# A change to a kernel

A Trainium2 kernel in raw Bass. Each change is traced through the code before it is run; then its result is given, and at the end why.

## The inputs

From the reference program:

~~~python
D_MODEL = 1024
BATCH = 1
SEQ = 256
DEPTH = 1
ATTN_GROUPS = ((128, 1), (512, 4), (2048, 16))
N_ATTN_GROUPS = len(ATTN_GROUPS)
ATTN_HEADS = 8
ATTN_HEAD_DIM = D_MODEL // 16
ATTN_GROUP_WIDTH = ATTN_HEADS * ATTN_HEAD_DIM
ATTN_QKV_WIDTH = N_ATTN_GROUPS * ATTN_GROUP_WIDTH
RET_HEADS = 4
RET_KEY_DIM = D_MODEL // 8
RET_VALUE_DIM = 2 * RET_KEY_DIM
RET_QK_WIDTH = RET_HEADS * RET_KEY_DIM
RET_V_WIDTH = RET_HEADS * RET_VALUE_DIM
RET_CHUNK = 128
N_BRANCHES = 2
IN_SPLITS = (ATTN_QKV_WIDTH, ATTN_QKV_WIDTH, ATTN_QKV_WIDTH,
             RET_QK_WIDTH, RET_QK_WIDTH, RET_V_WIDTH, RET_V_WIDTH,
             D_MODEL, D_MODEL)
IN_WIDTH = sum(IN_SPLITS)
N_EXPERT_GROUPS = 4
EXPERTS_PER_GROUP = 8
N_EXPERTS = N_EXPERT_GROUPS * EXPERTS_PER_GROUP
TOP_K_IN_GROUP = 2
EXPERT_FF = D_MODEL // 2
EPS = 1e-6
kernel_name = "hybrid_dilated_attn_retention_hmoe_block"
_drawn_inputs = setup_inputs
def setup_inputs(seed: int = 0) -> dict:
    key = jax.random.key(seed)
    ks = jax.random.split(key, 16)
    f32 = jnp.float32
    nrm = lambda k, shape, fan_in: jax.random.normal(k, shape, f32) * (fan_in ** -0.5)
    gain = lambda k, shape: 1.0 + 0.01 * jax.random.normal(k, shape, f32)
    return {
        "x": jax.random.normal(ks[0], (BATCH, SEQ, D_MODEL), f32),
        "g_mix": gain(ks[1], (DEPTH, D_MODEL)),
        "w_in": nrm(ks[2], (DEPTH, D_MODEL, IN_WIDTH), D_MODEL),
        "w_attn_branch": nrm(ks[3], (DEPTH, ATTN_GROUP_WIDTH, D_MODEL), ATTN_GROUP_WIDTH),
        "w_ret_branch": nrm(ks[4], (DEPTH, RET_V_WIDTH, D_MODEL), RET_V_WIDTH),
        "w_out": nrm(ks[5], (DEPTH, D_MODEL, D_MODEL), D_MODEL),
        "g_ffn": gain(ks[6], (DEPTH, D_MODEL)),
        "w_group_router": nrm(ks[7], (DEPTH, D_MODEL, N_EXPERT_GROUPS), D_MODEL),
        "b_group_router": 0.01 * jax.random.normal(ks[8], (DEPTH, N_EXPERT_GROUPS), f32),
        "w_expert_router": nrm(ks[9], (DEPTH, D_MODEL, N_EXPERTS), D_MODEL),
        "b_expert_router": 0.01 * jax.random.normal(ks[10], (DEPTH, N_EXPERTS), f32),
        "w_gate": nrm(ks[11], (DEPTH, N_EXPERTS, D_MODEL, EXPERT_FF), D_MODEL),
        "w_up": nrm(ks[12], (DEPTH, N_EXPERTS, D_MODEL, EXPERT_FF), D_MODEL),
        "w_down": nrm(ks[13], (DEPTH, N_EXPERTS, EXPERT_FF, D_MODEL), EXPERT_FF),
        "g_final": gain(ks[14], (D_MODEL,)),
    }
def setup_inputs(seed=0):
    import zlib
    import numpy as np
    out = dict(_drawn_inputs(seed))
    spreads = {}
    factors = {'b_group_router': 3.907, 'b_expert_router': 8.0, 'g_final': 33.124, 'g_ffn': 3.133}
    for name, (base, spread) in spreads.items():
        noise = np.random.default_rng([zlib.crc32(name.encode()), seed]).standard_normal(out[name].shape)
        drawn = base * np.exp(spread * noise) if base else spread * noise
        out[name] = __import__('jax').numpy.asarray(drawn.astype(out[name].dtype))
    for name, factor in factors.items():
        out[name] = (out[name] * factor).astype(out[name].dtype)
    return out
~~~

## The kernel

This version passes the check below. Parts that the changes do not touch are left out, as marked.

~~~python
from contextlib import ExitStack
import numpy as np
import concourse.bass as bass
from concourse import mybir
ALU = mybir.AluOpType
ACT = mybir.ActivationFunctionType
AX_X = mybir.AxisListType.X
F32 = mybir.dt.float32
F32R = mybir.dt.float32r
I32 = mybir.dt.int32
U32 = mybir.dt.uint32
BF16 = mybir.dt.bfloat16
P = 128
# ... lines 14 to 20 left out
SLOTS = 32
# ... lines 22 to 30 left out
def hybrid_block(nc, x, g_mix, w_in, w_attn, w_ret, w_out, g_ffn, w_router, b_router,
                 w_gate, w_up, w_down, g_final, out):
    T, D = x.shape
    TT = T // P
    KT = D // P
    NG = len(GROUPS)
    AW = HEADS * HEAD_DIM
    RK = D // 8
    RV = 2 * RK
# ... lines 40 to 44 left out
    ROUNDS = T // SLOTS
    PASSES = ROUNDS * NP
    CH = 4
    HALF = D // 2
# ... lines 49 to 69 left out
    with ExitStack() as ctx:
        def sb(name, shape, dt=F32):
            return ctx.enter_context(nc.sbuf_tensor(name, shape, dt))
        def sem(name):
            return ctx.enter_context(nc.semaphore(name))
        ps = ctx.enter_context(nc.psum_tensor("ps", [P, 8, 512], F32))
# ... lines 76 to 83 left out
        xs = store[:, 0:TT * D].rearrange("p (a d) -> p a d", a=TT)
        oAT = nc.alloc_sbuf_tensor_at("oAT", [P, 2, PAIRS, T], F32R, offset=store_at + 4 * TT * D)
        hn_at = -(-nc.sbuf_base // 32) * 32
        hn = sb("hn", [P, TT, KT, P])
        merged_hi = nc.alloc_sbuf_tensor_at("merged_hi", [P, KT, T], F32R, offset=hn_at)
        hT_at = -(-nc.sbuf_base // 32) * 32
        hT = sb("hT", [P, 2, KT, T], F32R)
        hT_slot = nc.alloc_sbuf_tensor_at("hT_slot", [P, 4096], F32, offset=hT_at)
        gain = sb("gain", [P, D])
        ident = sb("ident", [P, P])
        before = sb("before", [P, P], BF16)
# ... lines 95 to 98 left out
        mix_k = sb("mix_k", [P, KT])
# ... lines 100 to 104 left out
        d3_home = nc.alloc_sbuf_tensor_at("d3_home", [P, 2 * D], F32, offset=d3_at)
        AT_CROSS_ODD, AT_SAME, AT_FAR, AT_CROSS_EVEN = 0, 1, 2, 4
        table = bias_t[:, 0:(AT_CROSS_EVEN + 1) * P].rearrange("p (b q) -> p b q", q=P)
        BLOCKS = (((0, 0), (1, 0), (2, 0), (0, 1)), ((0, 0), (0, 1), (1, 1), (2, 1)))
# ... lines 109 to 115 left out
        rstd = sb("rstd", [P, 3, TT])
# ... lines 117 to 124 left out
        def carve(at):
            def take(n):
                at[0] += n
                return work[:, at[0] - n:at[0]]
            return take
        take = carve([0])
        probs = [take(UW) for u in range(4)]
        probsT = [take(UW) for u in range(4)]
        take = carve([0])
        junk = take(D)
        dist_i = take(P).bitcast(I32)
# ... lines 136 to 145 stand in the diff
        vR, swish = (mid[:, a:a + TT * 2 * RV].rearrange("p (a n) -> p a n", a=TT) for a in (0, TT * 2 * RV))
        take = carve([3072])
        oR = take(TT * 2 * RV).rearrange("p (a n) -> p a n", a=TT)
        take = carve([0])
        merged = take(KT * T).rearrange("p (k t) -> p k t", k=KT)
        merged_lo = nc.alloc_sbuf_tensor_at("merged_lo", [P, KT, T], F32R, offset=work_at + 4 * KT * T)
        take = carve([0])
        x2 = take(TT * D).rearrange("p (a d) -> p a d", a=TT)
        h2T = take(KT * T).rearrange("p (k t) -> p k t", k=KT)
        take = carve([0])
        xg = take(KT * P).rearrange("p (k s) -> p k s", k=KT)
        sg = take(FF)
        hid = take(FF)
        onehot = take(TT * P).rearrange("p (a s) -> p a s", a=TT)
        gated = take(TT * P).rearrange("p (a s) -> p a s", a=TT)
        d3_tail = take(2 * D)
        take = carve([0])
        hidT = take(FT * P).rearrange("p (f s) -> p f s", f=FT)
        take = carve([KT * P])
        yS = take(D)
# ... lines 166 to 200 left out
        logitsT = gatedT[:, 0:P]
        started = nc.alloc_sbuf_tensor_at("started", [1, PASSES, NP], F32, offset=wr_at)[:, :, :]
        order_f = gatedT[0:1, 0:PASSES]
        begin_f = gatedT[0:1, PASSES:2 * PASSES]
        res = hn[:, :, :, :].rearrange("p a k q -> p a (k q)")
        s_x = [sem(f"s_x{t}") for t in range(TT)]
        s_gain = sem("s_gain")
        s_wr = sem("s_wr")
# ... lines 209 to 216 stand in the diff
        hi_ready, lo_ready, chunk_used = sem("hi_ready"), sem("lo_ready"), sem("chunk_used")
        gate_loaded, up_loaded = sem("gate_loaded"), sem("up_loaded")
        down_loaded = sem("down_loaded")
        early = sem("early")
        order_chain, order_ready = sem("order_chain"), sem("order_ready")
        first_ready = sem("first_ready")
        s_out = sem("s_out")
        last_down = {f: sem(f"last_down{f}") for f in (1, 2)}
# ... lines 225 to 233 left out
        hT_psum = sem("hT_psum")
        hT_act = sem("hT_act")
        hT_dve = sem("hT_dve")
# ... lines 237 to 273 left out
        GI = D // 256
# ... lines 275 to 281 left out
        W_A, W_R, W_G, W_B = 2 * NG * P, 4 * RV, 2 * 512, D
        def raw(s, n):
            return ring[:, 0, s * RAW:s * RAW + n]
        def parts(s, n, steps, in_place=False):
            both = (high_part[:, s, 0:n], low_part[:, s, 0:n]) if in_place else (split[:, s, 0, 0:n], split[:, s, 1, 0:n])
            return [one.rearrange("p (k n) -> p k n", k=steps) for one in both]
# ... lines 288 to 292 left out
        G_AT, U_AT, D_AT = (3, 4, 5, 10), (7, 0, 1, 2), (8, 9, 6)
        def final_pass(eng):
            return eng.value_load(last_pass[0:1, 0:1], min_val=NP - 1, max_val=PASSES - 1)
        def bank(b, n=512):
            return ps[:, b, 0:n]
        def banks(b, n=1024):
            return ps[:, b:b + 2, :].rearrange("p b n -> p (b n)")[:, 0:n]
        def s_cols(u):
# ... lines 301 to 306 stand in the diff
            for t in range(TT):
                sp.dma_start(xs[:, t, :], x_v[:, t, :]).then_inc(s_x[t], 16)
            def load_quad(Q, piece, after_use=False, fill=(None,) * CH):
                for s in range(CH):
                    if after_use:
                        sp.wait_ge(chunk_used, CH * Q + s + 1 - CH)
                    elif not isinstance(Q, int) or Q > 0:
                        sp.wait_ge(lo_ready, CH * Q + s + 1 - CH)
# ... lines 315 to 332 left out
            def full_rows(view, c):
                def piece(s, m):
                    return raw(s, D), view[:, c + s, :]
# ... lines 336 to 350 left out
            def first_home(at, end):
                sp.dma_start(d3_home[:, at:end], wd_v[3][:, at:end]).then_inc(early, 16)
# ... lines 353 to 363 left out
            def load_whole(p, view, at, js, loaded):
                for j in js:
                    sp.dma_start(slots[at[j]], expert(view, p, j)).then_inc(loaded, 16)
            load_quad(Q_GATE, columns_of(gates_v, 2, 256, 0))
            sp.wait_ge(chunk_used, CH * Q_GATE)
# ... lines 369 to 383 left out
            def load_tail(p):
                sp.dma_start(d3_tail, expert(wd_v, p, 3)[:, 2 * D:4 * D]).then_inc(down_loaded, 16)
            def load_ups_downs(p, done):
# ... lines 387 to 390 left out
                sp.dma_start(d3_home[:, :], expert(wd_v, p, 3)[:, 0:2 * D]).then_inc(down_loaded, 16)
# ... lines 392 to 394 left out
            for s in range(CH):
                sp.wait_ge(chunk_used, CH * (Q_OUT + 1) + s + 1)
# ... lines 397 to 427 left out
            def last_piece(j, at, n_words, loaded):
# ... lines 429 to 432 left out
                sp.dma_start(to, expert(wd_v, q, j)[:, at:at + n_words]).then_inc(loaded, 16)
# ... lines 434 to 440 left out
            for t in range(TT):
                for h in range(2):
                    sp.wait_ge(fin[t], h + 1)
                    cols = slice(h * HALF, (h + 1) * HALF)
                    sp.dma_start(out_v[:, t, cols], res[:, t, cols]).then_inc(s_out, 16)
            sp.wait_ge(s_out, 16 * TT * 2)
        @block.gpsimd
        def _(pool):
# ... lines 449 to 453 left out
            def inv_root(n):
                for t in range(TT):
                    pool.wait_ge(ms_done, TT * n + t + 1)
                    pool.tensor_tensor(out=rstd[:, n, t:t + 1], in0=ms[:, n, t:t + 1], in1=half_neg[:, 0:1],
# ... lines 458 to 481 left out
            for at, n, ahead in ((AT_CROSS_ODD, 2, -1), (AT_CROSS_EVEN, 1, 1)):
                near = table[:, at:at + n, :]
# ... lines 484 to 500 left out
        def _(act):
            act.dma_start(mix_k[:, :], g_mix.rearrange("(p k) -> p k", k=KT)).then_inc(s_mix, 16)
            def high(Q, s, n):
                act.wait_ge(raw_loaded[s], 32 * Q + 32)
                if not isinstance(Q, int) or Q > 0:
                    act.wait_ge(chunk_used, CH * Q + s + 1 - CH)
                high_of = high_part[:, s, 0:n] if is_in_place(Q) else split[:, s, 0, 0:n]
                act.activation(high_of, raw(s, n), ACT.Copy).then_inc(hi_ready, 1)
            for t in range(TT):
                act.wait_ge(s_x[t], 16)
# ... lines 511 to 524 stand in the diff
                for s in range(CH):
                    high(3 * i + 1, s, W_A)
                act.wait_ge(chunk_used, CH * (3 * i + 1))
                act.activation(qT, by_parity(banks(0, NG * T)), ACT.Copy, scale=float(HEAD_DIM) ** -0.5).then_inc(aq_ev, 1)
                for s in range(CH):
                    high(3 * i + 2, s, W_A)
                for u in range(4):
                    act.wait_ge(as_ready, 4 * i + u + 1)
                    act.activation(probs[u], probs[u], ACT.Exp, bias=negmax[:, u:u + 1],
                                   accum_out=den[:, u:u + 1]).then_inc(ap_ready, 1)
                for u in range(2):
                    act.wait_ge(apt_done, 4 * i + u + 1)
                    act.activation(probsT[u], s_cols(u), ACT.Copy).then_inc(apt_act, 1)
# ... lines 538 to 542 left out
                at = slice(i, i + 1) if isinstance(i, int) else bass.ds(i, 1)
                act.activation(oAT[:, 0, at, :].rearrange("p c (q a) -> p c a q", a=TT),
                               bank(4, T).rearrange("p (c a q) -> p c a q", c=1, a=TT), ACT.Copy).then_inc(aoT_hi, 1)
            with act.Fori(0, PAIRS - 1) as i:
                attention(i, W_A)
            attention(PAIRS - 1, W_R)
            def turned_high(i):
                act.wait_ge(roT_done, i + 1)
                act.activation(oRT[:, 0, 4 * i:4 * i + 4, :].rearrange("p a t -> p (a t)"), banks(4),
                               ACT.Copy).then_inc(roT_hi, 1)
            act.wait_ge(age_done, 1)
            for h in range(RET_HEADS):
                act.activation(decay[:, h, :], age[:, :], ACT.Exp,
                               scale=float(np.log1p(-2.0 ** (-5.0 - h)))).then_inc(decay_done, 1)
            for i in range(TWOS):
                for s in range(CH):
                    high(Q_RET + 1 + 3 * i, s, W_R)
                act.wait_ge(chunk_used, CH * (Q_RET + 1 + 3 * i))
                act.activation(qkR.rearrange("p a t -> p (a t)"), banks(0), ACT.Copy).then_inc(rqk_ev, 1)
# ... lines 562 to 571 left out
                act.wait_ge(chunk_used, CH * (Q_RET + 2 + 3 * i))
                act.activation(vR.rearrange("p a t -> p (a t)"), banks(2), ACT.Copy).then_inc(rv_ev, 1)
                for s in range(CH):
                    if s == CH - 1:
                        act.wait_ge(chunk_used, CH * (Q_RET + 3 + 3 * i))
                        act.activation(swish.rearrange("p a t -> p (a t)"), banks(6), ACT.Silu).then_inc(r_swish, 1)
                    high(Q_RET + 3 + 3 * i, s, W_R if i < TWOS - 1 else W_G)
            for q in range(GI):
                for s in range(CH):
                    high(Q_GATE + 1 + q, s, W_G if q < GI - 1 else W_B)
                act.wait_ge(chunk_used, CH * (Q_GATE + 1 + q))
                for a, dst in ((0, gateA), (1, gateR)):
                    act.activation(dst[:, 2 * q:2 * q + 2, :].rearrange("p c t -> p (c t)"), bank(2 * (q % 2) + a),
# ... lines 585 to 590 left out
            for u, (a, e) in enumerate(MERGED):
                high(Q_OUT + u // CH, u % CH, W_B)
                act.wait_ge(b_sum, u + 1)
                act.activation(merged_hi[:, a:e, :], merged[:, a:e, :], ACT.Copy).then_inc(b_hi, 1)
            for s in range(1, CH):
                high(Q_OUT + 1, s, W_B)
            def square_rows(t):
                act.wait_ge(sq_done, TT + t)
                act.wait_ge(x2_ev, 2 * t + 2)
                act.activation(hn[:, t, :, :].rearrange("p k q -> p (k q)"), x2[:, t, :], ACT.Square,
# ... lines 601 to 607 stand in the diff
            for t in range(TT):
                act.wait_ge(rstd_done, TT + t + 1)
                act.activation(hn[:, t, :, :], x2[:, t, :].rearrange("q (p k) -> q k p", k=KT), ACT.Copy,
                               scale=rstd[:, 1, t:t + 1]).then_inc(hn_done, 1)
            for t in range(TT):
                act.wait_ge(d_route, 1)
                act.activation(ra[:, t, 0:N_GROUPS], ra[:, t, 0:N_GROUPS], ACT.Exp,
                               accum_out=r1[:, 2, t:t + 1]).then_inc(gexp, 1)
            act.wait_ge(d_route, 2)
            act.activation(r1[:, 6, :], r1[:, 5, :], ACT.Exp).then_inc(e2exp, 1)
            def one_pass(n):
                act.wait_ge(gate_done, n + 1)
                act.activation(sg, bank(2), ACT.Silu).then_inc(silu_done, 1)
                act.wait_ge(hidT_done, n + 1)
                act.activation(hidT.rearrange("p f s -> p (f s)"), bank(0), ACT.Copy).then_inc(hidT_ev, 1)
                for h in range(2):
                    act.wait_ge(down_done[h], n + 1)
                    act.activation(yS[:, h * HALF:(h + 1) * HALF], bank(2 + h), ACT.Copy).then_inc(yS_ev[h], 1)
# ... lines 626 to 629 left out
            def square_half(h, t):
                ins = act.activation(junk[:, h * HALF:(h + 1) * HALF], bank(4 + 2 * t + h), ACT.Square,
# ... lines 632 to 645 left out
            for h in range(2):
                cols = slice(h * HALF, (h + 1) * HALF)
                act.wait_ge(weighed[0], h + 1)
                act.activation(res[:, 0, cols], res[:, 0, cols], ACT.Copy, scale=rstd[:, 2, 0:1]).then_inc(fin[0], 1)
        @block.vector
        def _(dve):
            link, _n = chain(dve, dve_chain, 0)
            def low(Q, s, n):
                dve.wait_ge(hi_ready, CH * Q + s + 1)
                if is_in_place(Q):
                    dve.tensor_tensor(low_part[:, s, 0:n], raw(s, n), high_part[:, s, 0:n].bitcast(F32),
                                      ALU.subtract).then_inc(lo_ready, 1)
                else:
                    dve.tensor_tensor(split[:, s, 1, 0:n], raw(s, n), split[:, s, 0, 0:n].bitcast(F32),
                                      ALU.subtract).then_inc(lo_ready, 1)
            def permuted(ap):
                return ap.rearrange("q (p k) -> q k p", k=KT)
# ... lines 663 to 669 stand in the diff
                link(dve.tensor_single_scalar(resid_i, dist_i, GROUPS[g][1] - 1, ALU.bitwise_and))
                link(dve.tensor_copy(resid_f, resid_i))
# ... lines 672 to 705 stand in the diff
                for s in range(CH):
                    if s == 2:
                        dve.wait_ge(chunk_used, CH * (3 * i + 2))
                        dve.tensor_copy(kT, by_parity(banks(2, NG * T))).then_inc(ak_ev, 1)
                    low(3 * i + 2, s, W_A)
                def normalise(u):
                    dve.wait_ge(ap_ready, 4 * i + u + 1)
                    dve.reciprocal(rden[:, u:u + 1], den[:, u:u + 1]).then_inc(ap_rden, 1)
                    dve.wait_ge(ap_rden, 4 * i + u + 1)
                    dve.tensor_scalar(probs[u], probs[u], rden[:, u:u + 1], None, ALU.mult).then_inc(ap_norm, 1)
                dve.wait_ge(bias_done, NG)
                for u in range(4):
                    at = (1 - u // 2) * P
                    dve.wait_ge(as_done, 4 * i + u + 1)
                    dve.scalar_tensor_tensor(probs[u], bias_t[:, at:at + UW], slope[:, u % 2:u % 2 + 1], s_cols(u),
                                             ALU.mult, ALU.add).then_inc(as_chain, 1)
# ... lines 722 to 727 left out
                dve.tensor_scalar(slope[:, :], slope[:, :], 2.0 ** (-16.0 / HEADS), None, ALU.mult).then_inc(slope_chain, 1)
                dve.wait_ge(chunk_used, CH * (3 * i + 3))
# ... lines 730 to 733 left out
                for s in range(CH):
                    low(3 * i + 3, s, n_next)
                dve.wait_ge(aoT_hi, i + 1)
                at = slice(i, i + 1) if isinstance(i, int) else bass.ds(i, 1)
                dve.tensor_tensor(oAT[:, 1, at, :].rearrange("p c (q a) -> p c a q", a=TT),
                                  bank(4, T).rearrange("p (c a q) -> p c a q", c=1, a=TT),
                                  oAT[:, 0, at, :].bitcast(F32).rearrange("p c (q a) -> p c a q", a=TT),
                                  ALU.subtract).then_inc(aoT_lo, 1)
                dve.wait_ge(slope_chain, i + 1)
            with dve.Fori(0, PAIRS - 1) as i:
                attention(i, W_A)
            attention(PAIRS - 1, W_R)
            def turned_low(i):
                dve.wait_ge(roT_hi, i + 1)
                tiles = slice(4 * i, 4 * i + 4)
                dve.tensor_tensor(oRT[:, 1, tiles, :].rearrange("p a t -> p (a t)"), banks(4),
                                  oRT[:, 0, tiles, :].bitcast(F32).rearrange("p a t -> p (a t)"),
                                  ALU.subtract).then_inc(roT_lo, 1)
            for i in range(TWOS):
                n_next = W_R if i < TWOS - 1 else W_G
                for s in range(CH):
                    low(Q_RET + 1 + 3 * i, s, W_R)
                if i > 0:
                    turned_low(i - 1)
                for s in range(CH):
                    low(Q_RET + 2 + 3 * i, s, W_R)
# ... lines 760 to 789 left out
                dve.tensor_tensor(oR, oR, swish, ALU.mult).then_inc(r_out, 1)
                low(Q_RET + 3 + 3 * i, 3, n_next)
            for q in range(GI):
                for s in range(CH):
                    low(Q_GATE + 1 + q, s, W_G if q < GI - 1 else W_B)
                if q == 0:
# ... lines 796 to 798 left out
                    dve.tensor_tensor(wr[:, :, :], wr[:, :, :], gain_k[:, :].unsqueeze(2).to_broadcast([P, KT, NR]),
                                      ALU.mult).then_inc(wr_ready, 1)
# ... lines 801 to 803 left out
            for b in range(KT // 2):
                if b < KT // 2 - 1:
                    dve.wait_ge(bA_done, b + 1)
                else:
                    dve.wait_ge(chunk_used, CH * (Q_ATTN + 1))
                dve.tensor_tensor(merged[:, 2 * b:2 * b + 2, :], ps[:, 4 + b, :].rearrange("p (c t) -> p c t", c=2),
                                  gateA[:, 2 * b:2 * b + 2, :], ALU.mult).then_inc(bA_ev, 1)
            for s in range(CH):
                low(Q_WRET + 1, s, W_B)
            dve.wait_ge(bA_ev, KT // 2)
            def weigh_branch(u):
                tiles = slice(*MERGED[u])
# ... lines 816 to 818 left out
                else:
                    dve.wait_ge(chunk_used, CH * (Q_WRET + 2))
                dve.tensor_tensor(gateR[:, tiles, :], ps[:, 0:KT // 2, :].rearrange("p b (c t) -> p (b c) t", c=2)[:, tiles, :],
                                  gateR[:, tiles, :], ALU.mult).then_inc(b_tmp, 1)
            def add_branch(u):
                tiles = slice(*MERGED[u])
                dve.wait_ge(b_tmp, u + 1)
                dve.tensor_tensor(merged[:, tiles, :], merged[:, tiles, :], gateR[:, tiles, :], ALU.add).then_inc(b_sum, 1)
            def merged_low(u):
                tiles = slice(*MERGED[u])
                dve.wait_ge(b_hi, u + 1)
                dve.tensor_tensor(merged_lo[:, tiles, :], merged[:, tiles, :], merged_hi[:, tiles, :].bitcast(F32),
                                  ALU.subtract).then_inc(b_ready, 1)
            low(Q_OUT, 0, W_B)
# ... lines 833 to 837 left out
            low(Q_OUT, 1, W_B)
# ... lines 839 to 841 left out
            low(Q_OUT, 2, W_B)
# ... lines 843 to 845 left out
            low(Q_OUT, 3, W_B)
            merged_low(3)
            low(Q_OUT + 1, 0, W_B)
# ... lines 849 to 851 left out
            for s in range(1, CH):
                low(Q_OUT + 1, s, W_B)
            for t in range(TT):
                for h in range(2):
                    if 2 * t + h < 3:
                        dve.wait_ge(proj_done, 2 * t + h + 1)
                    else:
                        dve.wait_ge(chunk_used, CH * QUADS)
# ... lines 860 to 866 stand in the diff
                dve.wait_ge(sq_done, TT + t + 1)
                dve.tensor_scalar(ms[:, 1, t:t + 1], ss[:, 1, t:t + 1], 1.0 / D, EPS, ALU.mult,
                                  ALU.add).then_inc(ms_done, 1)
            dve.wait_ge(const_ready, 9)
            ids = rev_ids[:, 0:N_GROUPS]
            link(dve.tensor_scalar(ids, ids, -MASKED, None, ALU.mult))
            dve.wait_ge(logitsT_done, 1)
# ... lines 874 to 879 left out
            dve.scalar_tensor_tensor(lg[:, 0, :], lp[:, 0, :], rstd[:, 1, 0:1], br[:, :], ALU.mult, ALU.add)
            link(dve.scalar_tensor_tensor(lg[:, 1, :], lp[:, 1, :], rstd[:, 1, 1:2], br[:, :], ALU.mult, ALU.add))
# ... lines 882 to 884 left out
            for t in range(TT):
                ins = dve.scalar_tensor_tensor(rgb[:, t, :], gl[:, t, :], r1[:, 0, t:t + 1], ids, ALU.is_equal, ALU.mult)
            link(ins)
            link(dve.tensor_reduce(r1[:, 1, :], rgb, AX_X, ALU.max))
            for t in range(TT):
                el_g = lg[:, t, N_GROUPS:NR].rearrange("p (g n) -> p g n", g=N_GROUPS)
                ins = dve.scalar_tensor_tensor(el_g, rgb[:, t, :].unsqueeze(2).to_broadcast([P, N_GROUPS, PER_GROUP]),
                                               r1[:, 1, t:t + 1], el_g, ALU.subtract, ALU.add)
# ... lines 893 to 906 left out
            dve.scalar_tensor_tensor(pos[:, :, :], pp, 1.0, sel[:, :, :], ALU.add, ALU.mult).then_inc(weighted, 1)
# ... lines 908 to 911 left out
            def place_tokens(p, at):
                for t in range(TT):
                    dve.tensor_tensor(onehot[:, t, :].rearrange("p (j s) -> p j s", j=TEAM),
                                      slot_ids[:, bass.ds(at, SLOTS)].unsqueeze(1).to_broadcast([P, TEAM, SLOTS]),
                                      each(pos, t, p), ALU.is_equal).then_inc(P_built, 1)
            def weigh_tokens(p, n):
                dve.wait_ge(P_built, TT * n + TT)
                for t in range(TT):
                    dve.tensor_tensor(gated[:, t, :].rearrange("p (j s) -> p j s", j=TEAM),
                                      onehot[:, t, :].rearrange("p (j s) -> p j s", j=TEAM), each(gate, t, p),
                                      ALU.mult).then_inc(Pg_built, 1)
            def evict_part(u):
                dve.wait_ge(gather_part, u + 1)
                steps = slice(2 * u, 2 * u + 2)
                dve.tensor_tensor(xg[:, steps, :], bank(u % 2, 2 * P).rearrange("p (k s) -> p k s", k=2),
                                  gain_s[:, steps].unsqueeze(2).to_broadcast([P, 2, P]), ALU.mult).then_inc(xg_ev, 1)
            def evict_gather(n):
                for h in range(2):
                    dve.wait_ge(gather_done, 2 * n - 1 + h)
                    steps = slice(4 * h, 4 * h + 4)
                    dve.tensor_tensor(xg[:, steps, :], bank(h).rearrange("p (k s) -> p k s", k=4),
                                      gain_s[:, steps].unsqueeze(2).to_broadcast([P, 4, P]), ALU.mult).then_inc(xg_ev, 1)
            def finish_pass(n):
                dve.wait_ge(silu_done, n + 1)
                dve.wait_ge(up_done, n + 1)
                dve.tensor_tensor(hid, sg, bank(3), ALU.mult).then_inc(hid_ready, 1)
                dve.wait_ge(pgt_done, n + 1)
                dve.tensor_copy(gatedT[:, :], bank(1, T)).then_inc(pgt_ev, 1)
            place_tokens(0, 0)
            dve.tensor_tensor(rga, gl, per_row(0, N_GROUPS), ALU.subtract).then_inc(d_route, 1)
            dve.tensor_tensor(r1[:, 5, :], top[:, :, 1], top[:, :, 0], ALU.subtract).then_inc(d_route, 1)
# ... lines 943 to 958 left out
            dve.tensor_tensor(oh1[:, :, :], choice[:, 0, :, :], per_row(10, E), ALU.mult).then_inc(weighted, 1)
            link(dve.tensor_tensor(r1[:, 11, :], r1[:, 10, :], r1[:, 6, :], ALU.mult))
            link(dve.tensor_tensor(oh2[:, :, :], choice[:, 1, :, :], per_row(11, E), ALU.mult))
# ... lines 962 to 977 left out
            order_link(dve.tensor_tensor(started, started, begins, ALU.mult))
            order_link(dve.tensor_reduce(begin_f, started, AX_X, ALU.max))
            order_link(dve.scalar_tensor_tensor(begin_f, slot_ids[0:1, 0:PASSES], -1.0, begin_f, ALU.add, ALU.subtract))
            dve.tensor_scalar(order[:, 1, :], begin_f, float(SLOTS), None, ALU.mult).then_inc(order_ready, 1)
# ... lines 982 to 984 left out
            with dve.Fori(1, final_pass(dve) + 1) as n:
                p = dve.value_load(order[0:1, 0, bass.ds(n, 1)], min_val=0, max_val=NP - 1)
                at = dve.value_load(order[0:1, 1, bass.ds(n, 1)], min_val=0, max_val=(ROUNDS - 1) * SLOTS)
                place_tokens(p, at)
# ... lines 989 to 991 left out
            def weigh(h, t):
                cols = slice(h * HALF, (h + 1) * HALF)
                dve.tensor_tensor(res[:, t, cols], bank(4 + 2 * t + h), gain[:, cols], ALU.mult).then_inc(weighed[t], 1)
            dve.wait_ge(s_gain, 16)
            for t in range(TT):
                dve.wait_ge(sq_half, t + 1)
                weigh(0, t)
                dve.tensor_scalar(ms[:, 3, t:t + 1], ss[:, 3, t:t + 1], 1.0 / D, EPS, ALU.mult, ALU.add).then_inc(ms_half, 1)
            for t in range(TT):
                dve.wait_ge(ms_half, t + 1)
                dve.wait_ge(sq_done, 2 * TT + t + 1)
                dve.scalar_tensor_tensor(ms[:, 2, t:t + 1], ss[:, 2, t:t + 1], 1.0 / D, ms[:, 3, t:t + 1],
                                         ALU.mult, ALU.add).then_inc(ms_done, 1)
                weigh(1, t)
            dve.wait_ge(rstd_done, 2 * TT + 2)
            for h in range(2):
                cols = slice(h * HALF, (h + 1) * HALF)
                dve.wait_ge(weighed[1], h + 1)
                dve.tensor_scalar(res[:, 1, cols], res[:, 1, cols], rstd[:, 2, 1:2], None, ALU.mult).then_inc(fin[1], 1)
        @block.tensor
        def _(pe):
            def mm(o, l, r, start, stop, shared=False):
                return pe.matmul(o, lhsT=l, rhs=r, start=start, stop=stop, skip_group_check=shared)
            def mm3(o, l, r, start):
                mm(o, l[0], r[0], start, False, True)
                mm(o, l[0], r[1], False, False, True)
# ... lines 1018 to 1031 stand in the diff
                    pe.wait_ge(lo_ready, CH * Q + s + 1)
# ... lines 1033 to 1040 stand in the diff
                            ins = mm3(o, [w[a][:, kk, c * P:(c + 1) * P] for a in range(2)],
                                      [hT[:, a, k, :] for a in range(2)], k == 0 and c % 2 == 0)
                    return ins
                return use
            def rows(outs, own_bank, tokens=lambda t: slice(t * P, (t + 1) * P)):
                def use(s, w, kks=range(2)):
                    for kk in kks:
                        k = 2 * s + kk
                        for t in range(TT):
                            ins = mm3(outs[t], [hT[:, a, k, tokens(t)] for a in range(2)],
                                      [w[a][:, kk, :] for a in range(2)], k == 0 and (own_bank or t == 0))
# ... lines 1052 to 1074 stand in the diff
                pe.wait_ge(lo_ready, CH * (3 * i + 2) + 1)
                values(0, parts(0, W_A, 2), range(1))
                pe.wait_ge(ak_ev, i + 1)
                pe.wait_ge(aoT_lo, i + 1)
                for t in range(TT):
                    for g in range(NG):
                        for j in range(2):
                            dims = slice(j * HEAD_DIM, (j + 1) * HEAD_DIM)
                            o = s_cols(2 * t + j).rearrange("p (b q) -> p b q", q=P)
                            at = BLOCKS[t].index((g, t))
                            if g == 0:
                                ins = mm(o[:, 0:2, :] if t else o[:, 0:4:3, :], qT[dims, g, t, :], kT[dims, g, :, :],
                                         True, True)
                            else:
                                ins = mm(o[:, at, :], qT[dims, g, t, :], kT[dims, g, t, :], True, True)
                            if g == NG - 1:
                                ins.then_inc(as_done, 1)
                values(0, parts(0, W_A, 2), range(1, 2)).then_inc(chunk_used, 1)
                quad(3 * i + 2, W_A, 2, values, range(1, CH - 1))
                for u in range(4):
                    if u == 1:
                        quad(3 * i + 2, W_A, 2, values, range(CH - 1, CH))
                    pe.wait_ge(ap_norm, 4 * i + u + 1)
                    for c in range(UW // P):
                        ins = pe.transpose(s_cols(u)[:, c * P:(c + 1) * P], probs[u][:, c * P:(c + 1) * P], ident[:, :])
# ... lines 1100 to 1102 left out
                for t in range(TT):
                    if t == 1:
                        pe.wait_ge(apt_dve, 2 * i + 2)
                    for c, (g, s) in enumerate(BLOCKS[t]):
                        for j in range(2):
                            ins = mm(ps[j * HEAD_DIM:(j + 1) * HEAD_DIM, 4, t * P:(t + 1) * P],
# ... lines 1109 to 1111 left out
            def transpose_ret(i):
# ... lines 1113 to 1117 left out
                for j in range(2):
                    for c in range(2):
                        for t in range(TT):
                            ins = pe.transpose(ps[:, 4 + j, c * T + t * P:c * T + (t + 1) * P],
                                               oR[:, t, j * RV + c * P:j * RV + (c + 1) * P], ident[:, :])
                ins.then_inc(roT_done, 1)
            for i in range(TWOS):
                quad(Q_RET + 3 * i, W_R, 2, columns(4, 0, W_R))
                if i > 0:
                    transpose_ret(i - 1)
                quad(Q_RET + 1 + 3 * i, W_R, 2, rows([bank(2), bank(3)], True))
                pe.wait_ge(rqk_ev, i + 1)
                for j in range(2):
                    mm(ps[:, j, 0:T], qkR[:, 2 + j, 0:P], qkR[:, j, :], True, True)
                    mm(ps[:, j, T:T + P], qkR[:, 2 + j, P:T], qkR[:, j, P:T], True, True).then_inc(rat_done, 1)
                swish_gate = rows([bank(6), bank(7)], True)
                quad(Q_RET + 2 + 3 * i, W_R, 2, swish_gate, range(2))
                pe.wait_ge(rat_ev, 2 * i + 2)
                pe.wait_ge(rv_ev, i + 1)
                for j in range(2):
                    v0, v1 = (vR[:, t, j * RV:(j + 1) * RV] for t in range(TT))
                    mm(ps[:, 2 + j, 0:RV], attR[j][:, 0:P], v0, True, True)
                    mm(ps[:, 2 + j, RV:2 * RV], attR[j][:, P:2 * P], v0, True, False)
                    mm(ps[:, 2 + j, RV:2 * RV], attR[j][:, 2 * P:3 * P], v1, False, True).then_inc(ry_done, 1)
                quad(Q_RET + 2 + 3 * i, W_R, 2, swish_gate, range(2, CH))
            quad(Q_GATE, W_G, 2, columns(4, 0, W_G), in_place=True)
            transpose_ret(TWOS - 1)
            quad(Q_GATE + 1, W_G, 2, columns(4, 2, W_G), in_place=True)
            with pe.Fori(1, GI // 2) as i:
                for m in range(2):
                    pe.wait_ge(g_ready, 4 * i - 2 + 2 * m)
                    quad(Q_GATE + m + 2 * i, W_G, 2, columns(4, 2 * m, W_G), in_place=True)
            def branch(outs_from, c0, tile_of, oT, n_c, done):
                def use(s, w):
                    c = c0 + s
                    for j in range(KT):
                        ins = mm3(ps[:, outs_from + j // 2, (j % 2) * T:(j % 2 + 1) * T],
                                  [w[a][:, 0, j * P:(j + 1) * P] for a in range(2)],
                                  [oT[:, a, tile_of(c), :] for a in range(2)], c == 0 and j % 2 == 0)
                        if c == n_c - 1 and j % 2 == 1 and j < KT - 1:
                            ins.then_inc(done, 1)
                    return ins
                return use
            pe.wait_ge(aoT_lo, PAIRS + 1)
            pe.wait_ge(roT_lo, TWOS)
            quad(Q_ATTN, W_B, 1, branch(4, 0, lambda c: c, oAT, PAIRS, bA_done), in_place=True)
            pe.wait_ge(g_ready, 2 * GI)
            for m in range(2):
                quad(Q_WRET + m, W_B, 1, branch(0, CH * m, lambda c: c, oRT,
                                                2 * RET_HEADS, bR_done), in_place=True)
            pe.wait_ge(bA_ev, KT // 2)
            def project_out(j0):
                def use(s, w):
                    j = j0 + s
                    pe.wait_ge(b_ready, sum(a <= j for a, _e in MERGED))
                    for t in range(TT):
                        for h in range(2):
                            tokens = slice(t * P, (t + 1) * P)
                            ins = mm3(ps[:, 4 + 2 * t + h, :], [merged_hi[:, j, tokens], merged_lo[:, j, tokens]],
                                      [w[a][:, 0, h * HALF:(h + 1) * HALF] for a in range(2)], j == 0)
                            if j == KT - 1 and 2 * t + h < 3:
                                ins.then_inc(proj_done, 1)
                    return ins
                return use
            quad(Q_OUT, W_B, 1, project_out(0), in_place=True)
            quad(Q_OUT + 1, W_B, 1, project_out(CH), in_place=True)
            for h in range(2):
                for t in range(TT):
                    pe.wait_ge(x2_ev, 2 * t + h + 1)
                    for k in range(4):
                        at = h * HALF + k * P
                        ins = pe.transpose(ps[:, 2 * t + h, k * P:(k + 1) * P], x2[:, t, at:at + P], ident[:, :])
                    ins.then_inc(hT_psum, 1)
# ... lines 1191 to 1198 stand in the diff
            pe.wait_ge(logitsT_ev, 1)
            pe.transpose(ps[:, 1, 0:P], logitsT, ident[:, :]).then_inc(logits_done, 1)
            def begin_sum(t, h):
                mm(ps[:, 4 + 2 * t + h, :], ident[:, :], x2[:, t, h * HALF:(h + 1) * HALF], True, False, True)
            begin_sum(0, 0)
            begin_sum(0, 1)
            begin_sum(1, 0)
            pe.wait_ge(const_ready, 9)
            for place in range(2):
                pe.wait_ge(choice_ready, place + 1)
                mm(ps[:, 1, 0:E], before[:, :], choice[:, place, 0, :], place == 0, False, True)
                mm(ps[:, 1, E:2 * E], ones[:, :], choice[:, place, 0, :], False, False, True)
                ins = mm(ps[:, 1, E:2 * E], before[:, :], choice[:, place, 1, :], False, place == 1, True)
# ... lines 1212 to 1214 left out
            for j in range(TEAM):
                ins = mm(ps[0:NP, 2, j:j + 1], chosen[:, j, :], ones[:, 0:1], True, True)
            ins.then_inc(cnt_done, 1)
            def scatter(h, t):
                return mm(ps[:, 4 + 2 * t + h, :], gatedT[:, t * P:(t + 1) * P], yS[:, h * HALF:(h + 1) * HALF],
                          False, False, True)
            def team(b, w, steps, left, cols, n_steps):
                for k in steps:
                    for j in range(TEAM):
                        rows_j = slice(j * SLOTS, (j + 1) * SLOTS)
                        ins = mm(ps[rows_j, b, :], left[:, k, rows_j], w[j][k][:, cols], k == 0, k == n_steps - 1)
# ... lines 1226 to 1228 left out
            w_gate, w_up = ([steps_of(slots[a], FF, KT) for a in at] for at in (G_AT, U_AT))
            w_down = [steps_of(slots[a], D, FT) for a in D_AT] + [steps_of(d3_home, D, 2) + steps_of(d3_tail, D, 2)]
            def one_pass(n, first=False, last=False):
# ... lines 1232 to 1234 left out
                def gather(steps, width):
                    for k in steps:
                        for t in range(TT):
                            ins = mm(ps[:, k // width % 2, k % width * P:(k % width + 1) * P], hn[:, t, k, :], onehot[:, t, :],
                                     t == 0, t == TT - 1)
                    return ins
                def gates(steps):
                    return team(2, w_gate, steps, xg, slice(0, FF), KT)
                if first:
                    for t in range(TT):
                        pe.wait_ge(P_built, t + 1)
                        pe.wait_ge(hn_done, t + 1)
                        for k in range(4):
                            ins = mm(ps[:, k // 2, k % 2 * P:(k % 2 + 1) * P], hn[:, t, k, :], onehot[:, t, :],
# ... lines 1249 to 1260 left out
                    mm(ps[0:1, 3, NP:2 * NP], rounds[:, :], before[0:NP, 0:NP], True, True).then_inc(sched_psum, 1)
# ... lines 1262 to 1278 left out
                team(3, w_up, range(KT), xg, slice(0, FF), KT).then_inc(up_done, 1)
# ... lines 1280 to 1341 left out
~~~

## The check

Each version is built for the chip and then run in the instruction-level simulator with its race detector on. The run must end, and the outputs must be finite and agree with the reference within bounds. A version can fail by a data race, a semaphore race, a deadlock, NaN or inf, wrong values, a read of memory that it has not written, or a refusal by the build. The simulator fills memory that was never written with NaN and refuses most reads of bytes that still belong to an earlier tile.

## Change 1, to the kernel above

~~~diff
--- before.py
+++ after.py
@@ -136,10 +136,7 @@
         resid_i = take(P).bitcast(I32)
         resid_f = take(P)
         dist = take(P)
-        all_ones = take(P)
-        spread = take(T).rearrange("p (a q) -> p a q", a=TT)
-        roots = take(T)
-        normed = hn[:, :, :, :].rearrange("p a k q -> p (a k q)").rearrange("p (k t) -> p k t", k=KT)
+        normed = hn[:, :, :, :].rearrange("p a k q -> p a (k q)")
         take = carve([0])
         qkR = take(4 * T).rearrange("p (a t) -> p a t", a=4)
         attR = [take(3 * P) for _j in range(2)]
@@ -209,8 +206,7 @@
         s_gk = sem("s_gk")
         s_mix = sem("s_mix")
         dist_done, dil_done, bias_done = sem("dist_done"), sem("dil_done"), sem("bias_done")
-        ones_done, spread_done, roots_psum, roots_ev, normed_done = (sem("ones_done"), sem("spread_done"), sem("roots_psum"),
-                                                                     sem("roots_ev"), sem("normed_done"))
+        normed_done = sem("normed_done")
         wr_ready = sem("wr_ready")
         proj_done, x2_ev = sem("proj_done"), sem("x2_ev")
         raw_loaded = [sem(f"raw_loaded{s}") for s in range(CH)]
@@ -301,6 +297,10 @@
             return bank(4 + u, UW)
         def by_parity(ap):
             return ap.rearrange("p (g q a) -> p g a q", q=P, a=TT)
+        TURN_BANKS = 6
+        def turned(k):
+            at = k // TURN_BANKS * T
+            return ps[:, 2 + k % TURN_BANKS, at:at + T]
         block = ctx.enter_context(nc.Block())
         @block.sync
         def _(sp):
@@ -511,14 +511,14 @@
                 if t > 0:
                     act.wait_ge(sq_done, t)
                 act.activation(junk, xs[:, t, :], ACT.Square, accum_out=ss[:, 0, t:t + 1]).then_inc(sq_done, 1)
-            def normed_high(m):
-                act.wait_ge(normed_done, 2 * m + 2)
-                act.activation(hT[:, 0, 2 * m:2 * m + 2, :], normed[:, 2 * m:2 * m + 2, :], ACT.Copy).then_inc(hT_act, 1)
             high(0, 0, W_A)
-            act.wait_ge(roots_psum, 1)
-            act.activation(roots, bank(4, T), ACT.Copy).then_inc(roots_ev, 1)
+            act.wait_ge(s_mix, 16)
             for m in range(CH):
-                normed_high(m)
+                for k in (2 * m, 2 * m + 1):
+                    act.wait_ge(hT_psum, k % TURN_BANKS + 1)
+                    if k >= TURN_BANKS:
+                        act.wait_ge(hT_dve, k - TURN_BANKS + 1)
+                    act.activation(hT[:, 0, k, :], turned(k), ACT.Copy, scale=mix_k[:, k:k + 1]).then_inc(hT_act, 1)
                 if m < CH - 1:
                     high(0, m + 1, W_A)
             def attention(i, n_next):
@@ -601,7 +601,7 @@
                                accum_out=ss[:, 1, t:t + 1]).then_inc(sq_done, 1)
             square_rows(0)
             for h in range(2):
-                act.wait_ge(hT_psum, 2 * TT + 2 * h + 2)
+                act.wait_ge(hT_psum, TURN_BANKS + 2 * h + 2)
                 act.activation(h2T[:, 4 * h:4 * h + 4, P:2 * P], ps[:, 2 + h, :].rearrange("p (k t) -> p k t", k=4),
                                ACT.Copy).then_inc(hT_act, 1)
             square_rows(1)
@@ -663,7 +663,6 @@
             for j in range(2):
                 link(dve.memset(slope[:, j:j + 1], 2.0 ** (-8.0 * (j + 1) / HEADS)))
             dve.sem_inc(aoT_lo, 1)
-            dve.memset(all_ones, 1.0).then_inc(ones_done, 1)
             dve.wait_ge(const_ready, 3)
             dve.wait_ge(dist_done, 1)
             for g in range(1, NG):
@@ -672,34 +671,23 @@
                 dve.scalar_tensor_tensor(table[:, AT_FAR + g - 1, :], resid_f, MASKED, dist, ALU.mult,
                                          ALU.add).then_inc(dil_done, 1)
                 dve.wait_ge(dil_done, g)
-            for t in range(TT):
+            def mean_square(t):
                 dve.wait_ge(sq_done, t + 1)
                 dve.tensor_scalar(ms[:, 0, t:t + 1], ss[:, 0, t:t + 1], 1.0 / D, EPS, ALU.mult, ALU.add).then_inc(ms_done, 1)
+            def norm_rows(t, cols):
                 dve.wait_ge(rstd_done, t + 1)
-                dve.tensor_scalar(spread[:, t, :], ident[:, :], rstd[:, 0, t:t + 1], None, ALU.mult).then_inc(spread_done, 1)
+                dve.tensor_scalar(normed[:, t, cols], xs[:, t, cols], rstd[:, 0, t:t + 1], None, ALU.mult).then_inc(normed_done, 1)
+            mean_square(0)
+            norm_rows(0, slice(0, HALF))
+            mean_square(1)
+            norm_rows(0, slice(HALF, D))
+            norm_rows(1, slice(0, D))
             dve.wait_ge(s_mix, 16)
-            low(0, 0, W_A)
-            dve.wait_ge(roots_ev, 1)
-            def norm_columns(m):
-                dve.wait_ge(hT_psum, 3 if m < 2 else 4)
-                for k in (2 * m, 2 * m + 1):
-                    dve.scalar_tensor_tensor(normed[:, k, :], ps[:, k // 2, (k % 2) * T:(k % 2 + 1) * T], mix_k[:, k:k + 1],
-                                             roots, ALU.mult, ALU.mult).then_inc(normed_done, 1)
-            def normed_low(m):
-                dve.wait_ge(hT_act, m + 1)
-                dve.tensor_tensor(hT[:, 1, 2 * m:2 * m + 2, :], normed[:, 2 * m:2 * m + 2, :],
-                                  hT[:, 0, 2 * m:2 * m + 2, :].bitcast(F32), ALU.subtract).then_inc(hT_dve, 1)
-            norm_columns(0)
-            norm_columns(1)
-            normed_low(0)
-            low(0, 1, W_A)
-            normed_low(1)
-            norm_columns(2)
-            low(0, 2, W_A)
-            normed_low(2)
-            norm_columns(3)
-            low(0, 3, W_A)
-            normed_low(3)
+            for s in range(CH):
+                low(0, s, W_A)
+                for k in (2 * s, 2 * s + 1):
+                    dve.wait_ge(hT_act, k + 1)
+                    dve.scalar_tensor_tensor(hT[:, 1, k, :], turned(k), mix_k[:, k:k + 1], hT[:, 0, k, :].bitcast(F32), ALU.mult, ALU.subtract).then_inc(hT_dve, 1)
             def attention(i, n_next):
                 for s in range(CH):
                     low(3 * i + 1, s, W_A)
@@ -860,7 +848,7 @@
                     cols = slice(h * HALF, (h + 1) * HALF)
                     dve.tensor_tensor(x2[:, t, cols], bank(4 + 2 * t + h), xs[:, t, cols], ALU.add).then_inc(x2_ev, 1)
             for h in range(2):
-                dve.wait_ge(hT_psum, 2 * TT + 2 * h + 1)
+                dve.wait_ge(hT_psum, TURN_BANKS + 2 * h + 1)
                 dve.tensor_copy(h2T[:, 4 * h:4 * h + 4, 0:P],
                                 ps[:, h, :].rearrange("p (k t) -> p k t", k=4)).then_inc(hT_dve, 1)
             for t in range(TT):
@@ -1018,14 +1006,14 @@
                 return mm(o, l[1], r[0], False, False, True)
             def unread(n):
                 for _i in range(n):
-                    mm(ps[:, 7, 0:P], ident[:, :], ident[:, :], True, True)
+                    mm(ps[:, 0, 0:P], ident[:, :], ident[:, :], True, True)
             def transpose_rows(t):
-                pe.wait_ge(s_x[t], 16)
-                rows_t = xs[:, t, :].rearrange("q (p k) -> q k p", k=KT)
-                for k in range(KT):
-                    at = (k % 2) * T + t * P
-                    ins = pe.transpose(ps[:, k // 2, at:at + P], rows_t[:, k, :], ident[:, :])
-                    if k in (3, 7):
+                pe.wait_ge(normed_done, t + 2)
+                rows_t = normed[:, t, :].rearrange("q (p k) -> q k p", k=KT)
+                for b in range(TURN_BANKS):
+                    for k in range(b, KT, TURN_BANKS):
+                        ins = pe.transpose(turned(k)[:, t * P:(t + 1) * P], rows_t[:, k, :], ident[:, :])
+                    if t == TT - 1:
                         ins.then_inc(hT_psum, 1)
             def quad(Q, n, steps, use, chunks=range(CH), in_place=False):
                 for s in chunks:
@@ -1033,8 +1021,8 @@
                     ins = use(s, parts(s, n, steps, in_place))
                     ins.then_inc(chunk_used, 1)
             def columns(n_tiles, b, w_words):
-                def use(s, w):
-                    for kk in range(2):
+                def use(s, w, kks=range(2)):
+                    for kk in kks:
                         k = 2 * s + kk
                         for c in range(n_tiles):
                             o = ps[:, b + c // 2, (c % 2) * T:(c % 2 + 1) * T]
@@ -1052,23 +1040,18 @@
                     return ins
                 return use
             pe.wait_ge(const_ready, 1)
-            unread(6)
+            unread(16)
             transpose_rows(0)
+            transpose_rows(1)
             unread(2)
-            transpose_rows(1)
-            pe.wait_ge(ones_done, 1)
-            for t in range(TT):
-                pe.wait_ge(spread_done, t + 1)
-                ins = mm(ps[:, 4, t * P:(t + 1) * P], all_ones, spread[:, t, :], True, True)
-            ins.then_inc(roots_psum, 1)
-            unread(8)
-            pe.wait_ge(normed_done, 2)
-            unread(10)
             with pe.Fori(0, PAIRS) as i:
                 queries = columns(NG, 0, W_A)
                 for s in range(CH):
-                    pe.wait_ge(hT_dve, s + 1)
-                    quad(3 * i, W_A, 2, queries, range(s, s + 1))
+                    pe.wait_ge(lo_ready, CH * 3 * i + s + 1)
+                    for kk in range(2):
+                        pe.wait_ge(hT_dve, 2 * s + kk + 1)
+                        ins = queries(s, parts(s, W_A, 2), (kk,))
+                    ins.then_inc(chunk_used, 1)
                 quad(3 * i + 1, W_A, 2, columns(NG, 2, W_A))
                 pe.wait_ge(aq_ev, i + 1)
                 values = rows([bank(0, NG * P), bank(1, NG * P)], True, lambda t: slice(t, T, TT))
@@ -1191,8 +1174,8 @@
             pe.wait_ge(wr_ready, 1)
             for k in range(KT):
                 if k % 4 == 0:
-                    pe.wait_ge(hT_dve, 2 * TT + k // 4 + 1)
-                    pe.wait_ge(hT_act, 2 * TT + k // 4 + 1)
+                    pe.wait_ge(hT_dve, KT + k // 4 + 1)
+                    pe.wait_ge(hT_act, KT + k // 4 + 1)
                 for t in range(TT):
                     ins = mm(ps[t * 64:t * 64 + NR, 0, 0:P], wr[:, k, :], h2T[:, k, t * P:(t + 1) * P], k == 0, k == KT - 1)
             ins.then_inc(logitsT_done, 1)
~~~

### Trace

1. Hunks in order.
 - Carve: `all_ones`, `spread` and `roots` go; `normed` becomes a [P, TT, D] view of `hn`.
 - Semaphores: four go, `normed_done` stays.
 - New `TURN_BANKS = 6` and `turned(k)`: bank 2 + k%6, columns k//6*256 onward.
 - Scalar: waits `s_mix`, then writes `hT[:, 0, k]` from `turned(k)` for k = 0..7, one `hT_act` each. Its later `hT_psum` wait is rebased.
 - Vector: the memset goes; `mean_square`/`norm_rows` write `normed`; the low half of `hT` is taken per k. Its later `hT_psum` wait is rebased.
 - Tensor: `unread` moves to bank 0, `transpose_rows` reads `normed`, `columns` gains `kks`, the `roots` matmuls go, and the query loop is opened up per kk. The `hT_dve`/`hT_act` waits before the router are rebased.

2. `normed` and its shape. `hn` is [P, TT, KT, P], 2 x 1024 words; the new view is [P, 2, 1024], the same expression as `res`. `norm_rows(0, 0:512)`, `(0, 512:1024)` and `(1, 0:1024)` cover it all, so no word is read unwritten. The removed `take` calls were last in their carve, so `dist` and the names before it do not move.

3. Does Vector read `xs` before it lands? It never waits `s_x`. `mean_square(t)` waits `sq_done` t+1, and Scalar increments that after `act.wait_ge(s_x[t], 16)`. `norm_rows(0)` follows `mean_square(0)`, and `norm_rows(1)` follows `mean_square(1)`. The order is transitive.

4. Cycle through Pool? `inv_root(0)` waits `ms_done` 1, then 2. Vector issues `mean_square(0)`, waits `rstd_done` 1, issues `mean_square(1)`, then later waits `rstd_done` 2. At the wait for 1, `ms_done` is already on its way to 1. The old loop interleaved the same two waits, and `ms_done` still totals 2 for this stage. Pool's own position lies partly in omitted lines, but Vector asks it for nothing earlier than it did.

5. `normed_done` counts: three increments, 1 and 2 for row tile 0 and 3 for row tile 1. `pe.wait_ge(normed_done, t + 2)` gives 2 at t=0 and 3 at t=1. Both match what is read.

6. Transposes. For t=0: b=0 writes k=0 and k=6 (bank 2, columns 0 and 256), b=1 writes k=1 and k=7 (bank 3), b=2..5 write k=2..5 (banks 4..7), with no increment. For t=1 the same at +128, with one `hT_psum` per b, on the last k: six in all. `turned(7)` ends at column 512, inside the bank. Scalar waits `k % 6 + 1`: k=0 needs 1, whose carrier is the t=1, k=6 transpose. All four writes to bank 2 precede it, and the Trainium skill's tensor engine page says matmuls start and complete in program order. k=5 needs 6; k=6 needs 1; k=7 needs 2. Each bank is complete before its first reader.

7. PSUM bank conflicts. PE may write bank 3 while Scalar reads bank 2: different banks. The PSUM page warns that even two reads of one bank by Scalar and Vector collide. Vector reads `turned(k)` after `hT_act` k+1, so Scalar is by then on k+1, another bank, or further ahead. Could Scalar come back to bank 2 for k=6 while Vector still reads k=0 there? `act.wait_ge(hT_dve, k - TURN_BANKS + 1)` is 1 for k=6 and 2 for k=7; Vector's k=0 and k=1 reads are done. Vector reads k=6 (bank 2) after `hT_act` 7, when Scalar is on bank 3 at k=7, and Vector's k=1 read of bank 3 was required finished. No pair overlaps.
 `unread(2)` after the transposes writes bank 0, which neither reader touches.

8. PE's next writes. Queries, `columns(NG, 0, W_A)`: c=0,1 in bank 0, c=2 in bank 1; no conflict with banks 2..7 still being read. `columns(NG, 2, W_A)` writes banks 2 and 3 only after s=3, kk=1 waited `hT_dve` 8, so every `turned` read is over. Bank 4 onward comes later still. `unread` leaves has_written bits in bank 0, but the first query matmul has start true (k=0, c=0), which clears the bank; c=1 then overwrites, c=2 starts bank 1.

9. Open query loop. The wait `CH * 3 * i + s + 1` equals quad's `CH * Q + s + 1` at Q=3i. For s=0: kk=0 needs `hT_dve` 1, k=0; kk=1 needs 2. For s=3: 7 and 8. The high half comes through Vector's own `hT_act` wait. `ins` is the kk=1 matmul, so one `chunk_used` per s. For i of 1 or more the `hT_dve` waits already hold. Calls from `quad` pass two arguments and get `range(2)`.

10. Deadlock in the first trip? Scalar: `high(0,0)`, k=0,1, `high(0,1)`, k=2,3, `high(0,2)`, k=4,5, `high(0,3)`, k=6,7. Vector: `low(0,0)`, k=0,1, `low(0,1)`, and so on. Vector's `low(0,s)` needs `hi_ready` s+1, given before Scalar's k=2s. Scalar's only waits on Vector are `hT_dve` 1 and 2, reached in Vector's s=0. `high(0, ...)` has no `chunk_used` wait. Scalar's `s_mix` wait is on a DMA it issued first. No cycle.

11. Values and operands. `mix_k[p, k]` is g[p*8+k]; `"q (p k) -> q k p"` puts column p*8+k on partition p. High = x*rstd*g rounded to F32R; low = `(turned * mix_k) - high`, op0 mult and op1 subtract in that order. The Vector instruction has one PSUM tensor and one SBUF tensor, inside the one-PSUM-input rule. A Copy with a per-partition scale stands elsewhere in this kernel. `mix_k` is waited for on both engines.

12. Rebased counts. `hT_psum` 6, then h/t order: Vector waits 7 and 9 (t=0), Scalar 8 and 10 (t=1); the four later increments are h0t0, h0t1, h1t0, h1t1. `hT_act` and `hT_dve` are 8 each, so PE's `KT + k // 4 + 1` is 9 and 10. All match. Users in omitted lines, if any, are not seen.

13. Reuse of `hn`: Scalar's `merged_hi` overwrites it, and Scalar had waited `hT_psum` 6, the last transpose that reads `normed`. `probs` over `junk` and `dist`: Vector waited `sq_done` 2 and `bias_done`.

14. Weighing: no fault found. The riskiest new access is Scalar's return to banks 2 and 3 for k=6 and 7 beside Vector's reads; `act.wait_ge(hT_dve, k - TURN_BANKS + 1)` closes it. The remaining doubt is in unseen lines. The forecast is that the version should pass.

Verdict before the run: it passes the check (chance of passing: 89 in 100).

### Result

The version passed the check. It also gave the right result on a Trainium2 chip.

## Why change 1 passed

A near version failed with a data race:

~~~text
PsumBankConflict: PSUM bank conflict (core 0): DVE READ(ps) and the earlier Activation READ(ps) both use PSUM bank 0, partitions 0-31, and nothing orders them: the earlier instruction is Activation instruction #6 and engine DVE is only synchronized with Activation instructions through #5.
Prior Instruction I-855 : ACT Activation out=[dt.float32r@hT_set+256:[[4096, 128], [1, 256]]] in=[dt.float32@ps_set+256:[[4096, 128], [1, 256]], 0, dt.float32@mix_k_set+1:[[8, 128], [1, 1]], 0] func=ActivationFunctionType.Copy  update:S[hT_act]++1
[cut]
~~~

From that version to this one (the hunks that bear on the fault; 2 others are left out):

~~~diff
--- before.py
+++ after.py
@@ -298,4 +298,8 @@
         def by_parity(ap):
             return ap.rearrange("p (g q a) -> p g a q", q=P, a=TT)
+        TURN_BANKS = 6
+        def turned(k):
+            at = k // TURN_BANKS * T
+            return ps[:, 2 + k % TURN_BANKS, at:at + T]
         block = ctx.enter_context(nc.Block())
         @block.sync
@@ -508,12 +512,12 @@
                     act.wait_ge(sq_done, t)
                 act.activation(junk, xs[:, t, :], ACT.Square, accum_out=ss[:, 0, t:t + 1]).then_inc(sq_done, 1)
-            def turned_columns(k):
-                return ps[:, k // 2, (k % 2) * T:(k % 2 + 1) * T]
             high(0, 0, W_A)
             act.wait_ge(s_mix, 16)
             for m in range(CH):
-                act.wait_ge(hT_psum, m + 1)
                 for k in (2 * m, 2 * m + 1):
-                    act.activation(hT[:, 0, k, :], turned_columns(k), ACT.Copy, scale=mix_k[:, k:k + 1]).then_inc(hT_act, 1)
+                    act.wait_ge(hT_psum, k % TURN_BANKS + 1)
+                    if k >= TURN_BANKS:
+                        act.wait_ge(hT_dve, k - TURN_BANKS + 1)
+                    act.activation(hT[:, 0, k, :], turned(k), ACT.Copy, scale=mix_k[:, k:k + 1]).then_inc(hT_act, 1)
                 if m < CH - 1:
                     high(0, m + 1, W_A)
@@ -682,9 +686,7 @@
             for s in range(CH):
                 low(0, s, W_A)
-                dve.wait_ge(hT_psum, s + 1)
                 for k in (2 * s, 2 * s + 1):
                     dve.wait_ge(hT_act, k + 1)
-                    dve.scalar_tensor_tensor(hT[:, 1, k, :], ps[:, k // 2, (k % 2) * T:(k % 2 + 1) * T], mix_k[:, k:k + 1],
-                                             hT[:, 0, k, :].bitcast(F32), ALU.mult, ALU.subtract).then_inc(hT_dve, 1)
+                    dve.scalar_tensor_tensor(hT[:, 1, k, :], turned(k), mix_k[:, k:k + 1], hT[:, 0, k, :].bitcast(F32), ALU.mult, ALU.subtract).then_inc(hT_dve, 1)
             def attention(i, n_next):
                 for s in range(CH):
@@ -1005,12 +1007,12 @@
             def unread(n):
                 for _i in range(n):
-                    mm(ps[:, 7, 0:P], ident[:, :], ident[:, :], True, True)
+                    mm(ps[:, 0, 0:P], ident[:, :], ident[:, :], True, True)
             def transpose_rows(t):
                 pe.wait_ge(normed_done, t + 2)
                 rows_t = normed[:, t, :].rearrange("q (p k) -> q k p", k=KT)
-                for k in range(KT):
-                    at = (k % 2) * T + t * P
-                    ins = pe.transpose(ps[:, k // 2, at:at + P], rows_t[:, k, :], ident[:, :])
-                    if t == TT - 1 and k % 2 == 1:
+                for b in range(TURN_BANKS):
+                    for k in range(b, KT, TURN_BANKS):
+                        ins = pe.transpose(turned(k)[:, t * P:(t + 1) * P], rows_t[:, k, :], ident[:, :])
+                    if t == TT - 1:
                         ins.then_inc(hT_psum, 1)
             def quad(Q, n, steps, use, chunks=range(CH), in_place=False):
~~~

The place most likely to break is the turned rows in PSUM, which Scalar and Vector now both read: Scalar for the high half, Vector for the low half. The PSUM page states that two engines on one bank and quadrant at once collide, reads against reads included.

In the near version `turned_columns(k)` put each even k and k+1 in one bank, `ps[:, k // 2, ...]`. After `hT_act` 1 Vector read k=0 in bank 0 while Scalar could be reading k=1 there. The message shows this: Activation reads `ps_set+256` with `mix_k_set+1`, so k=1 in bank 0, and DVE is synchronized with Activation only through #5. The DVE read is likely that of k=0.

Here `turned(k)` gives k=0..5 the banks 2..7, one each. Vector at k waits `hT_act` k+1, so Scalar has finished k and works in another bank. Only k=6 and k=7 return to banks 2 and 3, and `act.wait_ge(hT_dve, k - TURN_BANKS + 1)` demands 1 and 2, so Vector's reads of k=0 and k=1 are done. In the other direction Vector reads k=6 only after `hT_act` 7. The transposes are safe too: `hT_psum` counts one per finished bank, on its last transpose at t=1, and `unread` moved to bank 0, which no turned row uses.

The trace in hindsight. The forecast was right. Step 7 decided it, with step 6 for PE's writes against the reads: it named the read-read rule, the return to banks 2 and 3 and the line that orders it. Recounted: waits of 1 and 2 for k=6 and k=7; six `hT_psum` increments; later waits 7 and 9, 8 and 10; `hT_dve` and `hT_act` at 8 before 9 and 10. All agree with the code. Step 4 leaned on Pool lines partly left out, step 12 on no unseen users of the counts, and step 13's `bias_done` part on Pool work partly left out. The pass settles those three doubts for the simulator, and the chip run gave the right result.

To carry over. When a change makes Scalar and Vector both read the same matmul results in PSUM, check bank by bank that one engine has left a bank before the other enters, since two reads conflict too; then check each return to a reused bank for a wait on the other engine's count.
